# A change to a kernel

A Trainium2 kernel in Tile for eight cores. Each change is traced through the code before it is run; then its result is given, and at the end why.

## The inputs

From the reference program:

~~~python
D_MODEL = 1024
BATCH = 1
SEQ = 512
DEPTH = 2
HEAD_DIM = 64
SB_HEADS = 8
SB_WIDTH = SB_HEADS * HEAD_DIM
CONV_CH = 512
CONV_WIDTH = 3
ATT_HEADS = 16
KV_HEADS = 4
GQA_REP = ATT_HEADS // KV_HEADS
ATT_WIDTH = ATT_HEADS * HEAD_DIM
KV_WIDTH = KV_HEADS * HEAD_DIM
IDX_HEADS = 8
IDX_DIM = 64
TOPK_MAX = 256
REL_BUCKETS = 32
REL_MAX_DIST = 128
FFN_HIDDEN = ((-(-8 * D_MODEL // 3) + 255) // 256) * 256
QBLOCK = 128
EPS = 1e-6
N_EVEN = (DEPTH + 1) // 2
N_ODD = DEPTH // 2
EVEN_IN = 3 * SB_WIDTH + 3 * CONV_CH
ODD_IN = ATT_WIDTH + 2 * KV_WIDTH + IDX_HEADS * IDX_DIM + IDX_DIM + IDX_HEADS
kernel_name = "hybrid_stickbreak_shortconv_dsa_block"
_drawn_inputs = setup_float32
def setup_float32(seed: int = 0) -> dict:
    key = jax.random.key(0)
    ks = jax.random.split(key, 14)
    f32 = jnp.float32
    nrm = lambda k, shape, fan_in: jax.random.normal(k, shape, f32) * fan_in ** -0.5
    return {
        'x': jax.random.normal(ks[0], (BATCH, SEQ, D_MODEL), f32),
        'norm_mix': 1.0 + 0.01 * jax.random.normal(ks[1], (DEPTH, D_MODEL), f32),
        'norm_ffn': 1.0 + 0.01 * jax.random.normal(ks[2], (DEPTH, D_MODEL), f32),
        'ev_w_in': nrm(ks[3], (N_EVEN, D_MODEL, EVEN_IN), D_MODEL),
        'ev_conv_w': nrm(ks[4], (N_EVEN, CONV_WIDTH, CONV_CH), CONV_WIDTH),
        'ev_w_out': nrm(ks[5], (N_EVEN, SB_WIDTH + CONV_CH, D_MODEL), SB_WIDTH + CONV_CH),
        'od_w_in': nrm(ks[6], (N_ODD, D_MODEL, ODD_IN), D_MODEL),
        'od_q_gain': 1.0 + 0.01 * jax.random.normal(ks[7], (N_ODD, HEAD_DIM), f32),
        'od_k_gain': 1.0 + 0.01 * jax.random.normal(ks[8], (N_ODD, HEAD_DIM), f32),
        'od_w_out': nrm(ks[9], (N_ODD, ATT_WIDTH, D_MODEL), ATT_WIDTH),
        'rel_bias': 0.5 * jax.random.normal(ks[10], (REL_BUCKETS, ATT_HEADS), f32),
        'ffn_w_gate': nrm(ks[11], (DEPTH, D_MODEL, FFN_HIDDEN), D_MODEL),
        'ffn_w_up': nrm(ks[12], (DEPTH, D_MODEL, FFN_HIDDEN), D_MODEL),
        'ffn_w_down': nrm(ks[13], (DEPTH, FFN_HIDDEN, D_MODEL), FFN_HIDDEN),
    }
def setup_float32(seed=0):
    import zlib
    import numpy as np
    out = dict(_drawn_inputs(seed))
    spreads = {}
    factors = {'norm_mix': 3.191,
     'norm_ffn': 12.887,
     'od_q_gain': 48.44,
     'od_k_gain': 54.881,
     'rel_bias': 8.0}
    for name, (base, spread) in spreads.items():
        noise = np.random.default_rng([zlib.crc32(name.encode()), seed]).standard_normal(out[name].shape)
        drawn = base * np.exp(spread * noise) if base else spread * noise
        out[name] = __import__('jax').numpy.asarray(drawn.astype(out[name].dtype))
    for name, factor in factors.items():
        out[name] = (out[name] * factor).astype(out[name].dtype)
    return out
def setup_inputs():
    return {k: jnp.asarray(v).astype(jnp.bfloat16) for k, v in setup_float32(0).items()}
~~~

## The kernel

This version passes the check below. Parts that the changes do not touch are left out, as marked.

~~~python
import math
import numpy as np
import ml_dtypes
from contextlib import ExitStack
import concourse.bass as bass
from concourse import mybir
AF = mybir.ActivationFunctionType
ALU = mybir.AluOpType
AX = mybir.AxisListType
BF = mybir.dt.bfloat16
F16 = mybir.dt.float16
F32 = mybir.dt.float32
G = [list(range(8))]
CORE = ("core_a", "core_b", "hbm")
NEG = -1.0e30
EPS = 1e-6
ROUNDS = 7
HEADS = [(gp * 8 + r, gp * 8 + 4 + r) for gp in range(2) for r in range(4)]
LNEXP = "natural_log_exp_and_others"
def input_shard_spec():
    return {
        "ev_conv_w": (None, None, CORE),
        "ffn_w_gate": (None, None, CORE),
        "ffn_w_up": (None, None, CORE),
        "ffn_w_down": (None, CORE, None),
    }
def _bucket_of(dist):
    d = np.maximum(dist, 1).astype(np.float32)
    large = 16 + (np.log(d / np.float32(16)) / np.float32(math.log(8.0)) * np.float32(16)).astype(np.int32)
    large = np.minimum(large, 31)
    return np.where(dist < 16, dist, large)
def _consts():
    i = np.arange(128)
    same = (i[:, None] % 64) == (i[None, :] % 64)
# ... lines 35 to 52 left out
    same = ((i[:, None] % 64) == (i[None, :] % 64)).astype(float)
# ... lines 54 to 64 left out
def kernel(tc, ins, outs):
# ... lines 66 to 77 left out
    with es:
        W = es.enter_context(tc.sbuf_pool(name="w", bufs=1))
        A = es.enter_context(tc.sbuf_pool(name="a", bufs=1))
        P = es.enter_context(tc.psum_pool(name="p", bufs=1))
        D = es.enter_context(tc.tile_pool(name="d", bufs=1, space=bass.MemoryType.DRAM))
        pid = nc.sync.partition_id()
        def ps(tag, shape=None, dt=F32):
            return P.tile(shape or [128, 512], dt, name="ps_" + tag, tag=tag)
        def sb(name, shape, dt=BF, tag=None):
            return A.tile(shape, dt, name=name, tag=tag or name)
        def fit(name, tag, cap, shape, dt=BF):
            t = A.tile([128, cap], dt, name=name, tag=tag)
            n = math.prod(shape[1:])
            ap = t[0:shape[0], 0:n]
            if len(shape) == 3:
                ap = ap.rearrange("p (a b) -> p a b", a=shape[1])
            elif len(shape) == 4:
                ap = ap.rearrange("p (a b c) -> p a b c", a=shape[1], b=shape[2])
            return ap
        pin = tc.keep_in_program_order
        def pin_pool():
            sends = [i for i in nc.cur_bb.bb.instructions if "RemoteDMA" in type(i).__name__]
            if len(sends) > 1:
                tc.add_manual_dep(sends[-1], sends[-2].name,
                                  mybir.DependencyInfo(mybir.DependencyClass.NoSync, mybir.DependencyReason.DATA), reason="send order")
        def coll(o, i, **kw):
            with tc.collective(replica_groups=G, shared_outs=[o], sems=1) as cc:
                inc = cc.remote_dma_broadcast_einops(o, i, remote_sem=cc.sems[0], **kw)
                cc.wait_inc(cc.sems[0], inc, acquire=[o])
        tc.keep_in_program_order(nc.scalar.preload_act_table_set(LNEXP))
        xn = [fit(f"xn{i}", f"og{i}", 1024, [128, 1024]) for i in range(4)]
        ident_t = W.tile([128, 128], BF, name="ident")
        nc.gpsimd.dma_start(out=ident_t[:], in_=ident_d[:, :])
        ident = ident_t[:]
        gsrc = W.tile([32, 128], BF, name="gsrc")
        nc.scalar.dma_start(out=gsrc[0:16, :], in_=ins["norm_mix"].rearrange("l (k p) -> (l k) p", p=128))
        nc.scalar.dma_start(out=gsrc[16:32, :], in_=ins["norm_ffn"].rearrange("l (k p) -> (l k) p", p=128))
        for t in range(4):
            nc.sync.dma_start(out=xn[t][:], in_=x[0, t * 128:(t + 1) * 128, :])
        w0 = W.tile([128, 4096], BF, name="w0", tag="bias")[:, 0:3072].rearrange("p (k s c) -> p k s c", k=8, s=6)
        win = ins["ev_w_in"]
        for slot, sec in ((0, 0), (1, 3), (2, 1), (3, 4), (4, 2), (5, 5)):
            nc.sync.dma_start(
                out=w0[:, :, slot, :],
                in_=win[0, :, bass.ds(pid * 64 + sec * 512, 64)].rearrange("(k p) c -> p k c", p=128))
        C = W.tile([128, 2304], BF, name="C")
        nc.sync.dma_start(out=C[:, 0:384], in_=cst_d[:, 0:384])
        tri, m8, cmask, ones, block, anti, pairT, same, pairn = (C[:, 128 * k:128 * (k + 1)] for k in range(9))
        carry = C[:, 2176:2304]
        sel = C[:, 1152:2176].rearrange("p (h c m) -> p h c m", h=2, c=4)
        cw = W.tile([128, 3], BF, name="cw")
        xo = A.tile([128, 1024], BF, name="xo", tag="qs")[0:64]
        for c in range(4):
            nc.sync.dma_start(out=xo[16 * c:16 * c + 16, :], in_=x[0, bass.ds(pid * 16 + 128 * c, 16), :])
        nc.sync.dma_start(out=C[:, 384:1152], in_=cst_d[:, 384:1152])
        wo0 = W.tile([128, 8, 1024], BF, name="wo0", tag="wo")
        for hf in range(2):
            for q4 in range(4):
                nc.sync.dma_start(out=wo0[hf * 64:(hf + 1) * 64, 2 * q4:2 * q4 + 2, :],
                                  in_=ins["ev_w_out"][0, hf * 512 + q4 * 128:hf * 512 + (q4 + 1) * 128, :].rearrange("(c p) n -> p c n", p=64))
        wg = W.tile([128, 8, 384], BF, name="wg")
        wu = W.tile([128, 8, 384], BF, name="wu")
        wd = W.tile([128, 3, 1024], BF, name="wd")
# ... lines 141 to 143 left out
        def load_up(l, ks=range(4)):
            for k in ks:
                for t_, nm in ((wg, "ffn_w_gate"), (wu, "ffn_w_up")):
                    nc.sync.dma_start(out=t_[:, 2 * k:2 * k + 2, 0:352], in_=ins[nm][l, k * 256:(k + 1) * 256, :].rearrange("(k p) c -> p k c", p=128))
        def load_down(l):
            for k in range(2):
                nc.sync.dma_start(out=wd[:, k, :], in_=ins["ffn_w_down"][l, k * 128:(k + 1) * 128, :])
            nc.sync.dma_start(out=wd[0:96, 2, :], in_=ins["ffn_w_down"][l, 256:352, :])
        cm = W.tile([64, 512], BF, name="cm")
        for c in range(4):
            nc.sync.dma_start(out=cm[16 * c:16 * c + 16, :], in_=causal_d[bass.ds(pid * 16 + 128 * c, 16), :])
        load_up(0, (0, 1))
        cstf = W.tile([128, 258 + 3 * ROUNDS], F32, name="cstf")
        qkg = W.tile([128, 2], BF, name="qkg")
        rb = W.tile([32, 16], BF, name="rb")
        oh = W.tile([32, 512], BF, name="oh")
# ... lines 160 to 166 left out
        w1 = W.tile([128, 8, 2120], BF, name="w1")
        wid = W.tile([128, 8, 2, 64], BF, name="wid")
        gate_d = D.tile([8, 64], BF, name="gate_d")
        def after(n, ap, keep=lambda i: i):
            g = keep(nc.sync.dma_start(out=gate_d[n:n + 1, 0:ap.shape[1]], in_=ap))
            return tc.issue_after(g.ins)
        epsb = W.tile([128, 1], F32, name="epsb")
        nc.vector.memset(epsb[:], EPS)
        warm = W.tile([128, 512], BF, name="warm")
        nc.vector.memset(warm[:], 0.0)
        def warmup(n, lhsT=None, rhs=None, tag="t1"):
            pw_ = ps(tag)
            for _ in range(n):
                nc.tensor.matmul(pw_[:] if lhsT is None else pw_[0:lhsT.shape[1], :], lhsT if lhsT is not None else warm[:, 0:128], rhs if rhs is not None else warm[:], start=True, stop=True)
        mm = lambda *a, **k: pin(nc.tensor.matmul(*a, **k))
        act = lambda *a, **k: pin(nc.scalar.activation(*a, **k))
        dve = nc.vector
        ss = A.tile([128, 4], F32, name="ss")
        lnv = A.tile([128, 4], F32, name="lnv")
        rs = A.tile([128, 4], F32, name="rs")
        ptb = [[ps("z%d" % (2 * h + k), [128, 4, 256], BF) for k in range(2)] for h in range(2)]
        xTh = [A.tile([128, 8, 256], BF, name=f"xT{h}", tag=("xT", "xTb")[h]) for h in range(2)]
        pw0 = ps("t1")
        def square(t, eng):
            junk = sb("junk%d" % (t % 2), [128, 1024], BF, tag=("hl", "hr")[t % 2])
            if eng == 0:
                act(junk[:], xn[t][:], AF.Square, accum_out=ss[:, t:t + 1])
            else:
                pin(dve.scalar_tensor_tensor(out=junk[:], in0=xn[t][:], scalar=1.0, in1=xn[t][:],
                                             op0=ALU.mult, op1=ALU.mult, accum_out=ss[:, t:t + 1]))
        def fill0(n):
            for _ in range(n):
                mm(pw0[:], warm[:, 0:128], warm[:], start=True, stop=True)
        def turn_x(t):
            h, o = divmod(t, 2)
            for kt in range(8):
                pin(nc.tensor.transpose(ptb[h][kt // 4][:, kt % 4, o * 128:(o + 1) * 128], xn[t][:, kt * 128:(kt + 1) * 128], ident))
        def copy_x(h, kt, eng):
            src, g = ptb[h][kt // 4][:, kt % 4, :], gT[:, kt:kt + 1]
            if eng == 0:
                act(xTh[h][:, kt, :], src, AF.Copy, scale=g)
            else:
                pin(dve.tensor_scalar_mul(xTh[h][:, kt, :], src, g))
        fill0(6)
# ... lines 211 to 213 left out
        gT = W.tile([128, 32], F32, name="gT")
# ... lines 215 to 217 left out
        rhi = A.tile([128, 4], BF, name="rhi")
        rlo = A.tile([128, 4], BF, name="rlo")
        R = sb("R", [128, 512], F32, tag="x1")
        half = lambda h: slice(256 * h, 256 * h + 256)
        def row_scale(h):
            c_ = slice(2 * h, 2 * h + 2)
            act(lnv[:, c_], ss[:, c_], AF.Ln, bias=epsb[:], scale=1.0 / 1024)
            act(rs[:, c_], lnv[:, c_], AF.Exp, scale=-0.5)
        def split_scale(h):
            c_ = slice(2 * h, 2 * h + 2)
            pin(dve.tensor_copy(rhi[:, c_], rs[:, c_]))
            pin(dve.tensor_tensor(out=rlo[:, c_], in0=rs[:, c_], in1=rhi[:, c_], op=ALU.subtract))
        def spread_scale(h):
            pR = ps("z0", [128, 256])
            for t in range(2):
                for k, r_ in enumerate((rhi, rlo)):
                    mm(pR[:, t * 128:(t + 1) * 128], r_[:, 2 * h + t:2 * h + t + 1].to_broadcast([128, 128]), ident, start=k == 0, stop=k == 1)
            return pR
        kts = (4, 5, 6, 7, 0, 1, 2, 3)
        def proj(pp, slots, h, part=slice(0, 8)):
            for kt in kts[part]:
                mm(pp, w0[:, kt, slots, :], xTh[h][:, kt, :], start=kt == kts[0], stop=kt == kts[-1])
# ... lines 240 to 242 left out
        for kt in range(8):
            copy_x(0, kt, 0 if kt < 4 else 1)
        row_scale(0)
        square(2, 0)
# ... lines 247 to 253 left out
        pA0 = ps("b0", [128, 256])
        proj(pA0[:], slice(0, 2), 0)
        pR = spread_scale(0)
        square(3, 0)
        row_scale(1)
        act(R[:, half(0)], pR[:], AF.Copy)
        pA1 = ps("z3", [128, 256])
        proj(pA1[:], slice(0, 2), 1, slice(0, 4))
        pB0 = ps("b1", [128, 256])
        proj(pB0[:], slice(2, 4), 0)
        proj(pA1[:], slice(0, 2), 1, slice(4, 8))
        AT = A.tile([128, 512], BF, name="AT")
        BT = A.tile([128, 512], BF, name="BT")
        CV = A.tile([128, 512], BF, name="CV", tag="catR")
        gg = A.tile([128, 512], BF, name="gg")
        yy = fit("yy", "fsum0", 512, [128, 512], F32)
        cwf = A.tile([128, 3], F32, name="cwf")
        h_ = slice(64, 128)
        def scaled(dst, src, h):
            pin(dve.tensor_tensor(out=dst[:, half(h)], in0=src[:], in1=R[:, half(h)], op=ALU.mult))
        def gate(h):
            pin(dve.tensor_tensor(out=gg[h_, half(h)], in0=BT[h_, half(h)], in1=CV[h_, half(h)], op=ALU.mult))
        def conv0(h):
            if h:
                act(yy[h_, half(h)], gg[h_, half(h)], AF.Copy, scale=cwf[h_, 2:3])
            else:
                pin(dve.tensor_scalar_mul(yy[h_, half(h)], gg[h_, half(h)], cwf[h_, 2:3]))
        def conv(h, eng):
            a, b = 256 * h, 256 * h + 256
            for k in (1, 2):
                a_ = max(a, k)
                pin(dve.scalar_tensor_tensor(out=yy[h_, a_:b], in0=gg[h_, a_ - k:b - k], scalar=cwf[h_, 2 - k:3 - k], in1=yy[h_, a_:b], op0=ALU.mult, op1=ALU.add))
            pin(eng.tensor_tensor(out=cat4[h_, 2 * h:2 * h + 2], in0=own(AT[h_])[:, 2 * h:2 * h + 2], in1=own(yy[h_])[:, 2 * h:2 * h + 2], op=ALU.mult))
        cat = A.tile([128, 512], BF, name="cat")
        own = lambda ap: ap.rearrange("p (c s f) -> p c s f", c=4, s=8)
        cat4 = cat[:].rearrange("p (s c f) -> p c s f", s=8, c=4)
        split_scale(1)
# ... lines 291 to 293 left out
        pB1 = ps("z2", [128, 256])
        proj(pB1[:], slice(2, 4), 1)
        pC0 = ps("t0", [128, 256])
        proj(pC0[:], slice(4, 6), 0, slice(0, 4))
        act(R[:, half(1)], pR[:], AF.Copy)
        pin(nc.scalar.preload_act_table(AF.Softplus))
# ... lines 300 to 314 left out
        pin(dve.tensor_tensor(out=later[1][:], in0=spt[2][:, 128:256], in1=spt[3][:], op=ALU.add))
        pin(dve.tensor_tensor(out=later[0][:, 0:128], in0=spt[1][:, 128:256], in1=spt[2][:, 0:128], op=ALU.add))
        pin(dve.tensor_tensor(out=later[0][:, 128:256], in0=spt[1][:, 256:384], in1=later[1][:], op=ALU.add))
        proj(pC0[:], slice(4, 6), 0, slice(4, 8))
        scaled(CV, pC0, 0)
        gate(0)
        conv0(0)
        pC1 = ps("b1", [128, 256])
        proj(pC1[:], slice(4, 6), 1)
        scaled(CV, pC1, 1)
        gate(1)
        wts = {}
        for b in (3, 2, 1, 0):
            if b == 0:
# ... lines 329 to 331 left out
                vS0 = A.tile([128, 4, 64], BF, name="vS0")
# ... lines 333 to 354 left out
        xoT = A.tile([128, 8, 64], BF, name="xoT")
        pin(dve.tensor_copy(xoT[:], pxo[:]))
        ebf = W.tile([16, 1024], BF, name="ebf")
# ... lines 358 to 360 left out
        ed = D.tile([16, 1024], BF, name="ed")
# ... lines 362 to 364 left out
        catR = A.tile([128, 8, 64], BF, name="catR")
        coll(catR[:], cat[:].rearrange("p (s f) -> p s f", s=8), rearrange="R p S f -> S p R f")
        warmup(1, lhsT=cat[:, 0:128], tag="z1")
        def count(rows):
            return len(range(64)[rows])
        class Norm:
            def __init__(self, gcol, name):
                self.gcol, self.name = gcol, name
                self.pn = ps("t1", [128, 64])
                self.xg = sb("xg", [128, 8, 64], F32)
                self.sq = sb("sq", [128, 8, 64], BF)
            def feed(self, xt, kts=(0, 8), rows=slice(0, 64), mm=True, gain=True):
                (a, b) = kts
                pin(nc.scalar.activation(self.sq[:, a:b, rows], xt[:, a:b, rows], AF.Square))
                if mm:
                    self.sums(kts, rows)
                if gain:
                    self.gain(xt, kts, rows)
            def gain(self, xt, kts=(0, 8), rows=slice(0, 64), eng=None, to=None):
                (a, b) = kts
                pin((eng or nc.vector).tensor_tensor(out=(self.xg if to is None else to)[:, a:b, rows], in0=xt[:, a:b, rows],
                                            in1=gT[:, self.gcol + a:self.gcol + b].unsqueeze(2).to_broadcast([128, b - a, rows.stop - rows.start]), op=ALU.mult))
            def sums(self, kts, rows):
                for kt in range(*kts):
                    self.last = nc.tensor.matmul(self.pn[:, rows], ones, self.sq[:, kt, rows], start=kt == 0, stop=kt == 7, skip_group_check=True)
                    pin(self.last)
            def rstd(self, parts=(slice(0, 64),), k=0):
                if k == 0:
                    self.l = sb("nl", [128, 64], F32)
                    self.r = sb("nr", [128, 64], F32)
                rows = parts[k]
                nc.scalar.activation(self.l[:, rows], self.pn[:, rows], AF.Ln, bias=epsb[:], scale=1.0 / 1024)
                return nc.scalar.activation(self.r[:, rows], self.l[:, rows], AF.Exp, scale=-0.5)
            def apply(self, h, kts=(0, 8), rows=slice(0, 64)):
                (a, b) = kts
                return nc.vector.tensor_tensor(out=h, in0=self.xg[:, a:b, rows],
                                        in1=self.r[:, rows].unsqueeze(1).to_broadcast([128, b - a, count(rows)]), op=ALU.mult)
        def out_proj(w_, a_, tags, xres, xout, gcol, name, parts, RC, l):
            spans = ((0, 4), (4, 7), (7, 8))
            def stages(hs, send, spread_r):
                nm = Norm(gcol, name)
                first = [i for i, r in enumerate(RC) if parts[0].start <= r.start < parts[0].stop]
                def project(k, j):
                    a, b = spans[j]
                    po = ps(tags[k][j], [128, b - a, 32])
                    for ct in range(a, b):
                        for c in range(8):
                            pin(nc.tensor.matmul(po[:, ct - a, :], w_()[:, c, ct * 128:(ct + 1) * 128], a_(k, c), start=c == 0, stop=c == 7))
                    return po
                def residual(k, j, po):
                    a, b = spans[j]
                    pin(nc.vector.tensor_tensor(out=xout[:, a:b, parts[k]], in0=po[:], in1=xres[:, a:b, parts[k]], op=ALU.add))
                    nm.feed(xout, kts=spans[j], rows=parts[k], gain=False, mm=False)
                def raw(a, b):
                    pin(nc.vector.tensor_tensor(out=hs[0][:, a:b, :], in0=xout[:, a:b, RC[0]],
                                                in1=gT[:, gcol + a:gcol + b].unsqueeze(2).to_broadcast([128, b - a, count(RC[0])]), op=ALU.mult))
                for j in range(3):
                    residual(0, j, project(0, j))
                    if j != 1:
                        raw(*((0, 4), (), (4, 8))[j])
                        send(0, j // 2)
                for i in first[1:]:
                    nm.gain(xout, rows=RC[i])
                po = project(1, 0)
                nm.sums((0, 8), parts[0])
                pin(nm.rstd(parts, 0))
                residual(1, 0, po)
                for i in first[1:]:
                    pin(nm.apply(hs[i][:], rows=RC[i]))
                    send(i)
                spread_r(nm.r[:, RC[0]])
                if l == 0:
                    with after(6, hs[1][0:1, 0, 0:12]):
                        load_down(0)
                for j in (1, 2):
                    residual(1, j, project(1, j))
                def late():
                    nm.sums((0, 8), parts[1])
                    nm.gain(xout, rows=parts[1])
                    pin(nm.rstd(parts, 1))
                    pin(nc.scalar.preload_act_table(AF.Silu))
                    for i in range(len(RC)):
                        if i not in first:
                            pin(nm.apply(hs[i][:], rows=RC[i]))
                            send(i)
                    if l == 0:
                        with after(1, hs[-1][0:1, 0, 0:12]):
                            nc.sync.dma_start(out=cstf[:], in_=cstf_d[:, :])
                            for k in range(4):
                                nc.sync.dma_start(out=w1[:, 2 * k:2 * k + 2, 1536:2120], in_=w1v[:, 2 * k:2 * k + 2, 1536:2120])
                            nc.sync.dma_start(out=ed[:], in_=ebf[:])
                return late
            return stages
        x1 = A.tile([128, 8, 64], F32, name="x1")
        def ffn(RC, l, stages, more, back, steps, sems, outs_):
            NR = len(RC)
            hs = [fit(f"hs{l}_{i}", f"hs{i}", 160, [128, 8, count(rows)]) for i, rows in enumerate(RC)]
            halls = [fit(f"hall{l}_{i}", f"hall{i}", 1280, [128, 8, 8 * count(rows)] if i else [128, 2, 8, 4 * count(rows)]) for i, rows in enumerate(RC)]
            n0 = count(RC[0])
            rall = A.tile([128, 8, n0], F32, name=f"rall{l}")
            with tc.collective(replica_groups=G, shared_outs=[t[:] for t in halls] + outs_ + [rall[:]], sems=NR + sems + 2) as cc:
                def spread_r(r):
                    inc = cc.remote_dma_broadcast_einops(rall[:], r, remote_sem=cc.sems[NR + sems], repeat="R p f -> S p R f")
                    pin_pool()
                    cc.wait_inc(cc.sems[NR + sems], inc, acquire=[rall[:]])
                def send(i, k=None):
                    to, src = (halls[i], hs[i]) if i else (halls[0][:, k], hs[0][:, 4 * k:4 * k + 4, :])
                    sem = cc.sems[NR + sems + 1 if k else i]
                    inc = cc.remote_dma_broadcast_einops(to, src.rearrange("p k f -> p (k f)"), remote_sem=sem, repeat="R p f -> S p R f")
                    pin_pool()
                    cc.wait_inc(sem, inc, acquire=[to])
                late = stages(hs, send, spread_r)
                hds = {}
                def front(i):
                    n = count(RC[i])
                    pg = ps(("b0", "z0")[i % 2], [128, 3, 8 * n])
                    pu = ps(("b1", "z1")[i % 2], [128, 3, 8 * n])
                    for m in range(3):
                        for pp, w_ in ((pg, wg), (pu, wu)):
                            for kt in range(8):
                                pin(nc.tensor.matmul(pp[:, m, :], w_[:, kt, m * 128:(m + 1) * 128], halls[i][:, :, kt * n:(kt + 1) * n] if i else halls[0][:, kt // 4, :, kt % 4 * n:(kt % 4 + 1) * n], start=kt == 0, stop=kt == 7))
                        if i == 0 and m == 0:
                            late()
                            more(cc, halls)
                    sg = fit(f"sgl{l}_{i}", f"sg{i % 2}", 480, [128, 3, 8 * n], F32)
                    if i == 0:
                        scale = rall[:].rearrange("p r f -> p (r f)").unsqueeze(1).to_broadcast([128, 3, 8 * n])
                        pin(nc.vector.tensor_tensor(out=sg[:], in0=pg[:], in1=scale, op=ALU.mult))
                        pin(nc.scalar.activation(sg[:], sg[:], AF.Silu))
                        pin(nc.gpsimd.tensor_tensor(out=sg[:], in0=sg[:], in1=scale, op=ALU.mult))
                    else:
                        pin(nc.scalar.activation(sg[:], pg[:], AF.Silu))
                    hd = fit(f"hid{l}_{i}", f"hid{i % 2}", 480, [128, 3, 8 * n])
                    pin(nc.vector.tensor_tensor(out=hd[:], in0=pu[:], in1=sg[:], op=ALU.mult))
                    hds[i] = hd
                for step, i in steps:
                    if step == "front":
                        front(i)
                    elif step == "back":
                        back(cc, i, hds[i])
                    else:
                        step(cc, i)
        def down(part, hd, n, tags, act_only=False):
            per = 1024 // (8 * n) // 2
            per = min(per, 8 // len(tags)) if len(tags) > 2 else per
            ct = k = 0
            while ct < 8:
                c1 = min(ct + per, 8)
                pd = ps(tags[k % len(tags)], [128, c1 - ct, 8 * n])
                for c in range(ct, c1):
                    for m in range(3):
                        pin(nc.tensor.matmul(pd[:, c - ct, :], wd[:, m, c * 128:(c + 1) * 128], hd[:, m, :], start=m == 0, stop=m == 2))
                dst, src = part(ct, c1, pd)
                if k % 2 == 0 or act_only:
                    cp = nc.scalar.activation(dst, src, AF.Copy)
                else:
                    cp = nc.vector.tensor_copy(dst, src)
                pin(cp)
                ct, k = c1, k + 1
        x2 = A.tile([128, 8, 64], F32, name="x2")
        RC0 = (slice(0, 12), slice(12, 32), slice(32, 52), slice(52, 64))
        NR = len(RC0)
        xb = A.tile([128, 8, 64], BF, name="xb", tag="x3b")
        recs = [fit(f"rec0_{i}", f"rec{i}", 1280, [128, 8, 8 * count(r)]) for i, r in enumerate(RC0)]
        nm1 = []
        def more0(cc, halls):
            pass
        bias = W.tile([128, 4096], BF, name="bias", tag="bias")[:].rearrange("p (k c) -> p k c", k=8)
        def back0(cc, i, hd):
            n = count(RC0[i])
            part = fit(f"part0_{i}", f"part{i}", 1280, [128, 8, 8, n])
            down(lambda c, d, pd: (part[:, :, c:d, :], pd[:].rearrange("p c (s f) -> p s c f", s=8)), hd, n,
                 ("b0", "b1", "z0", "z3") if i == NR - 1 else ("z2", "z3"))
            if i != 2:
                with after((2, 4, 0, 5)[i], part[0:1, 0, 7 if i else 0, 0:12]):
                    if i == 0:
                        for k in range(4):
                            nc.sync.dma_start(out=w1[:, 2 * k:2 * k + 2, 1024:1536], in_=w1v[:, 2 * k:2 * k + 2, 1024:1536])
                    for k in ((0, 1), (2, 3, 4, 5), (), (6, 7))[i]:
                        nc.sync.dma_start(out=w1[:, k, 0:1024], in_=w1v[:, k, 0:1024])
            inc = cc.remote_dma_broadcast_einops(recs[i][:], part[:].rearrange("p s c f -> p s (c f)"), remote_sem=cc.sems[NR + i], rearrange="R p S f -> S p R f")
            cc.wait_inc(cc.sems[NR + i], inc, acquire=[recs[i][:]])
# ... lines 547 to 552 left out
        def total0(cc, i):
# ... lines 554 to 557 left out
            if i < 1:
                psum = fit(f"fsum{i}", f"fsum{i}", 512, [128, 8, n], F32)
                pin(nc.vector.tensor_reduce(out=psum[:].rearrange("p c f -> p (c f)"), in_=recs[i][:].rearrange("p s f -> p f s"), op=ALU.add, axis=AX.X))
            else:
                psum = ps(("z2", "t0", "z1")[i - 1], [128, 8, n])
                for s in range(8):
# ... lines 564 to 566 left out
            if i != 2:
                rows = slice(RC0[2].start, 64) if i == 3 else rows
                nm1[0].gain(x2, rows=rows, to=xb)
                nm1[0].gain(x2, rows=rows, eng=nc.gpsimd)
        def sums0(cc, i):
            nm1[0].sums((0, 8), slice(RC0[1].start, 64) if i else RC0[0])
        def fill(n):
            def f(cc, tag):
                wps = ps(tag)
                for _ in range(n):
                    pin(nc.tensor.matmul(wps[:], warm[:, 0:128], warm[:], start=True, stop=True))
            return f
        halves = (slice(0, 32), slice(32, 64))
        ffn(RC0, 0, out_proj(lambda: wo0, lambda k, c: catR[:, c, halves[k]], (("b0", "b1", "z0"), ("z1", "z2", "z3")), xoT, x1, 16, "h0", halves, RC0, 0),
            more0, back0,
            [("front", 0), ("front", 1), ("back", 0), ("front", 2), ("back", 1), (total0, 0), ("front", 3), (sums0, 0), ("back", 2), ("back", 3),
# ... lines 583 to 586 left out
        h1 = A.tile([128, 8, 64], BF, name="h1")
        qi = A.tile([128, 4, 128], BF, name="qi")
        qb = A.tile([128, 8, 128], BF, name="qb")
        nc.gpsimd.memset(qi[:], 0.0)
        nc.gpsimd.memset(qb[:], 0.0)
        gq = W.tile([128, 2], F32, name="gq")
        kiT = A.tile([128, 64], BF, name="kiT")
        kiA = A.tile([128, 8, 64], BF, name="kiA")
        kA = fit("kA", "xT", 4096, [128, 8, 128])
        vD = D.tile([8, 64, 256], BF, name="vD")
        vS = A.tile([128, 4, 256], BF, name="vS")
        kn = A.tile([128, 128], BF, name="kn")
        kc = A.tile([128, 128], F32, name="kc")
        vO = A.tile([64, 256], BF, name="vO")
        wsel = A.tile([128, 4], F32, name="wsel")
        dwt = A.tile([128, 4, 128], BF, name="dwt")
        dwn = A.tile([128, 4, 128], BF, name="dwn")
# ... lines 604 to 607 left out
        rmx = A.tile([128, 2], F32, name="rmx")
        thr = A.tile([128, ROUNDS, 2], F32, name="thr")
        rg = A.tile([128, 1], F32, name="rg")
        offs = A.tile([128, ROUNDS * 3], F32, name="offs")
        base = A.tile([128, 2], F32, name="base")
        klim = A.tile([128, 2], F32, name="klim")
        nc.gpsimd.memset(klim[:, 0:1], 384.0)
        nc.gpsimd.memset(klim[:, 1:2], 256.0)
        pre = A.tile([128, ROUNDS, 2], F32, name="pre")
        cnt = A.tile([128, ROUNDS, 2], F32, name="cnt")
        cnd = A.tile([128, ROUNDS, 2], BF, name="cnd")
        at = A.tile([128, 2, 8, 32], BF, name="at")
        nmx = A.tile([128, 8], F32, name="nmx")
        mm = lambda *a, **k: pin(nc.tensor.matmul(*a, **k))
        act = lambda *a, **k: pin(nc.scalar.activation(*a, **k))
        dve = nc.vector
        def dummies(n, tag):
            pw_ = ps(tag) if isinstance(tag, str) else tag
            for _ in range(n):
                mm(pw_[:], warm[:, 0:128], warm[:], start=True, stop=True)
        with tc.collective(replica_groups=G, shared_outs=[kiA[:], kA[:], vD[:]], sems=3) as cc:
# ... lines 629 to 636 left out
            r2 = A.tile([128, 2], F32, name="r2")
# ... lines 638 to 642 left out
            with after(3, kiA[0:1, 0, 0:16]):
                nc.sync.dma_start(out=C[:, 1152:2304], in_=cst_d[:, 1152:2304])
                wo1 = W.tile([128, 8, 1024], BF, name="wo1", tag="wo")
                for h2 in range(2):
                    if h2:
                        for gp in range(2):
                            for h in range(8):
                                ew = bass.AP(ed[:].tensor, (gp * 8 + h) * 1024, [[1, 16], [128, 4], [1, 624]])
                                nc.sync.dma_start(out=bias[16 * h:16 * h + 16, 4 * gp:4 * gp + 4, :], in_=ew[:, :, bass.ds(112 - pid * 16, 512)])
                    for q4 in range(2):
                        r0 = HEADS[4 * q4][h2] * 64
                        for q2 in range(2):
                            nc.sync.dma_start(out=wo1[h2 * 64:(h2 + 1) * 64, 4 * q4 + 2 * q2:4 * q4 + 2 * q2 + 2, :],
                                              in_=ins["od_w_out"][0, r0 + q2 * 128:r0 + (q2 + 1) * 128, :].rearrange("(c p) n -> p c n", p=64))
            for h2 in range(2):
# ... lines 658 to 665 left out
            for h2 in range(2):
                s = slice(64 * h2, 64 * h2 + 64)
                pin(dve.tensor_scalar(out=wsel[s, :], in0=pwv[s, :, h2], scalar1=r2[s, 1:2], scalar2=sc_, op0=ALU.mult, op1=ALU.mult))
            for k in range(2):
                for s in (slice(0, 64), slice(64, 128)):
                    act(qi[s, 2 * k:2 * k + 2, s], pqi[k][s], AF.Copy)
            for hp in range(4):
# ... lines 673 to 680 left out
            def q_proj(n):
                for _ in range(min(n, len(groups))):
                    j, h2 = groups.pop(0)
                    c0 = HEADS[j][h2] * 64
                    for kt in range(8):
                        mm(pq[h2 * 64:h2 * 64 + 64, j * 64:(j + 1) * 64], w1[:, kt, c0:c0 + 64], h1[:, kt, :], start=kt == 0, stop=kt == 7)
            rls = []
            for hp in range(4):
# ... lines 689 to 691 left out
                if hp % 2 == 0:
                    act(rl[:], pdt[:], AF.Relu)
                else:
                    pin(dve.tensor_scalar_max(rl[:], pdt[:], 0.0))
                rls.append(rl)
            def score(p_, w_, hp, first=False):
                return mm(p_[:], w_[:, hp, :], rls[hp][:], start=first, stop=hp == 3, skip_group_check=True)
# ... lines 699 to 719 left out
            def bias_mm(c, gps_, tag):
                w = 128 * (c + 1)
                pl = lgp[c] = ps(tag, [128, len(gps_), w])
                flat = pl[:].rearrange("p a b -> p (a b)")
                if len(gps_) > 1:
                    mm(flat, warm[:, 0:128], warm[:, 0:2 * w], start=True, stop=False, skip_group_check=True)
                for k, gp in enumerate(gps_):
                    lg[c, gp] = pl[:, k, :]
                    mm(lg[c, gp], anti, bias[:, 4 * gp + 3 - c, 0:w], start=len(gps_) == 1, stop=False, skip_group_check=True)
            def qk_mm(c, gps_):
                for gp in gps_:
                    mm(lg[c, gp], qb[:, 4 * gp + c, :], kA[:, :, gp * 64:(gp + 1) * 64].rearrange("p r (c f) -> p c r f", c=4)[:, 0:c + 1],
                       start=False, stop=c == 0, skip_group_check=True)
            def mask_mm(c, gps_, m, last):
                w = 128 * (c + 1)
                for gp in gps_:
                    mm(lg[c, gp][:, 0:min(w, 256)], sel[:, 1, c, :], m[:, 0:min(w, 256)], start=False, stop=last, skip_group_check=True)
                    if w > 256:
                        mm(lg[c, gp][:, 256:w], sel[:, 0, c, :], m[:, 0:w - 256], start=False, stop=last, skip_group_check=True)
            psk = []
            def cut_scores(h):
                if h == 0:
                    psk.append(ps("t0", [128, 256]))
                s, c_ = slice(64 * h, 64 * h + 64), slice(256 - 256 * h, 512 - 256 * h)
                mm(psk[0][s, :], pairT[0:64, s], cm[:, c_], start=True, stop=False, skip_group_check=True)
                for hp in range(4):
                    mm(psk[0][s, :], dwt[:, hp, s], rls[hp][:, c_], start=False, stop=hp == 3, skip_group_check=True)
            jd = sb("jd", [128, 512], BF, tag="AT")
            ja = sb("ja", [128, 512], BF, tag="BT")
            stp = lambda r: offs[:, 2 * ROUNDS + r:1 + 2 * ROUNDS + r]
            pnn = ps("t1", [128, ROUNDS])
            for r in range(ROUNDS):
                act(ja[:], psc[:], AF.Sign, scale=-1.0, bias=thr[:, r, 1:2], accum_out=cnt[:, r, 1:2])
                pin(dve.tensor_scalar(out=jd[:], in0=sca, scalar1=thr[:, r, 0:1], scalar2=None, op0=ALU.is_lt, op1=ALU.add, accum_out=cnt[:, r, 0:1]))
                pin(dve.tensor_tensor(out=cnd[:, r, :], in0=cnt[:, r, :], in1=klim[:], op=ALU.is_le))
                mm(pnn[:, r:r + 1], same, cnd[:, r, 0:1], start=True, stop=False, skip_group_check=True)
                mm(pnn[:, r:r + 1], same, cnd[:, r, 1:2], start=False, stop=True, skip_group_check=True)
                pin(dve.tensor_scalar_add(pre[:, r, :], offs[:, 2 * r:2 + 2 * r], thr[:, r, 0:1]))
                if r + 1 < ROUNDS:
                    pin(dve.scalar_tensor_tensor(out=thr[:, r + 1, :], in0=pnn[:, r:r + 1].to_broadcast([128, 2]), scalar=stp(r), in1=pre[:, r, :], op0=ALU.mult, op1=ALU.add))
                if r == 0:
                    act(hsq[:, 0:128], pkk[:], AF.Square)
                    act(kc[:], pkk[:], AF.Copy, scale=gq[:, 1:2])
                    q_proj(3)
                    psk_ = ps("z2", [128, 128])
                    mm(psk_[:], block, hsq[:, 0:128], start=True, stop=True)
                    q_proj(4)
                elif r == 1:
                    q_proj(4)
                    act(hl[:, 0:128], psk_[:], AF.Ln, bias=epsb[:], scale=1.0 / 64)
                    act(hr[:, 0:128], hl[:, 0:128], AF.Exp, scale=-0.5)
                    pin(nc.gpsimd.tensor_tensor(out=kn[:], in0=kc[:], in1=hr[:, 0:128], op=ALU.mult))
                    inc = cc.remote_dma_broadcast_einops(kA, kn[:], remote_sem=cc.sems[1], repeat="R p f -> S p R f")
                    pin_pool()
                    cc.wait_inc(cc.sems[1], inc, acquire=[kA])
                elif r == 2:
                    act(hsq[:], pq[:], AF.Square)
                    act(qs[:, 0:256], pq[:, 0:256], AF.Copy)
                    pss = ps("z2", [128, 512])
                    mm(pss[:], block, hsq[:], start=True, stop=True)
                    pv = ps("z1", [64, 256])
                    for kt in range(6):
                        mm(pv[:], h1[:, kt, :], w1[:, kt, 1280:1536], start=kt == 0, stop=False)
                elif r == 3:
                    act(hl[:], pss[:], AF.Ln, bias=epsb[:], scale=1.0 / 64)
                    for kt in range(6, 8):
                        mm(pv[:], h1[:, kt, :], w1[:, kt, 1280:1536], start=False, stop=kt == 7)
                    cut_scores(0)
                    dummies(1, "z0")
                elif r == 4:
                    act(hr[:], hl[:], AF.Exp, scale=-0.5)
                    act(qs[:, 256:512], pq[:, 256:512], AF.Copy)
                    for gp in range(2):
                        for h2 in range(2):
                            s = slice(h2 * 64, h2 * 64 + 64)
                            v4 = lambda ap: ap[s, gp * 256:(gp + 1) * 256].rearrange("p (r c f) -> p c r f", r=4, c=4)
                            pin(nc.gpsimd.tensor_tensor(out=qb[s, gp * 4:gp * 4 + 4, s].rearrange("p c (r f) -> p c r f", r=4), in0=v4(qs), in1=v4(hr), op=ALU.mult))
                    cut_scores(1)
                    dummies(1, "z0")
                elif r == 5:
                    act(vO[:], pv[:], AF.Copy)
                    inc = cc.remote_dma_broadcast_einops(vD[:], vO[:], remote_sem=cc.sems[2], repeat="R p f -> S R p f")
                    pin_pool()
                    cc.wait_inc(cc.sems[2], inc, acquire=[vD[:]])
                    for q in range(8):
                        vload = nc.sync.dma_start(out=vS[16 * q:16 * q + 16, :, :], in_=vD[q].rearrange("(c f) n -> f c n", c=4))
                    bias_mm(3, (0,), "z0")
                    bias_mm(2, (0,), "z2")
                    bias_mm(3, (1,), "z1")
                    bias_mm(2, (1,), "b0")
            pin(dve.scalar_tensor_tensor(out=base[:], in0=pnn[:, ROUNDS - 1:ROUNDS].to_broadcast([128, 2]), scalar=stp(ROUNDS - 1), in1=pre[:, ROUNDS - 1, :], op0=ALU.mult, op1=ALU.add))
        with tc.issue_after(vload.ins):
            load_up(1)
            load_down(1)
        qk_mm(3, (0,))
        qk_mm(2, (0,))
        qk_mm(3, (1,))
        qk_mm(2, (1,))
        lo_, hi_ = base[:, 0:1], base[:, 1:2]
        psk = psk[0]
        ul = sb("ul", [128, 256], BF)
        ee = sb("ee", [128, 256], BF)
        cu = sb("cu", [128, 256], F16)
        vv = sb("vv", [128, 256], BF)
        cts = A.tile([128, 2], F32, name="cts")
        ctb = A.tile([128, 2], BF, name="ctb")
        room = A.tile([128, 1], F32, name="room")
        prm = ps("t1", [128, 1])
        pin(dve.tensor_scalar(out=ul[:], in0=psk[:], scalar1=lo_, scalar2=None, op0=ALU.is_lt, op1=ALU.add, accum_out=cts[:, 0:1]))
        pin(dve.scalar_tensor_tensor(out=ee[:], in0=psk[:], scalar=hi_, in1=ul[:], op0=ALU.is_lt, op1=ALU.subtract, accum_out=cts[:, 1:2]))
        act(ctb[:], cts[:], AF.Copy)
        mask_mm(3, (0, 1), ul, False)
        mask_mm(2, (0,), ul, False)
        mm(prm[:], same, ctb[:, 0:1], start=True, stop=False, skip_group_check=True)
        mm(prm[:], carry, ctb[:, 1:2], start=False, stop=True, skip_group_check=True)
        mask_mm(2, (1,), ul, False)
        pin(dve.tensor_tensor_scan(out=cu[:, ::-1], data0=ee[:, ::-1], data1=warm[:, 0:256], initial=0.0, op0=ALU.add, op1=ALU.add))
        pin(dve.tensor_scalar(out=room[:], in0=prm[:], scalar1=-1.0, scalar2=384.0, op0=ALU.mult, op1=ALU.add))
        pin(dve.scalar_tensor_tensor(out=vv[:], in0=cu[:], scalar=room[:], in1=ee[:], op0=ALU.is_le, op1=ALU.mult))
        bias_mm(1, (0, 1), "z3")
        mask_mm(3, (0, 1), vv, True)
        mask_mm(2, (0, 1), vv, True)
        qk_mm(1, (0, 1))
        prs, pts, pat = {}, {}, [ps("b1", [128, 2, 4, 32]), None]
        def r_max(c):
            if c < 2:
                pair = lgp[c][:]
                pin(dve.tensor_reduce(out=nmx[:, 2 * c:2 * c + 2], in_=pair, op=ALU.max, axis=AX.X, negate=True))
            else:
                for gp in range(2):
                    q = 2 * c + gp
                    pin(dve.reduce_max(out=nmx[:, q:q + 1], in_=lg[c, gp], axis=AX.X, negate=True))
        def expo(c, gp):
            q, w = 2 * c + gp, 128 * (c + 1)
            prs[q] = fit(f"pr{q}", ("part", "rec")[gp] + str(c), 1280, [128, w])
            act(prs[q], lg[c, gp], AF.Exp, bias=nmx[:, q:q + 1])
        units = [[(3, 0)], [(3, 1)], [(2, 0)], [(2, 1)], [(1, 0), (1, 1)], [(0, 0), (0, 1)]]
        def turn(u, tag):
            n = units[u][0][0] + 1
            pts[u] = ps(tag, [128, len(units[u]) * n, 128], BF)
            for j, (c, gp) in enumerate(units[u]):
                for kt in range(n):
                    pin(nc.tensor.transpose(pts[u][:, j * n + kt, :], prs[2 * c + gp][:, kt * 128:(kt + 1) * 128], ident))
        def spread(u):
            n = len(units[u]) * (units[u][0][0] + 1)
            prT[u] = A.tile([128, n, 128], BF, name=f"prT{u}", tag="prT%d" % (u % 4))
            pin(dve.tensor_copy(prT[u][:], pts[u][:]))
        def apply_v(u):
            for j, (c, gp) in enumerate(units[u]):
                n = c + 1
                for h2 in range(2):
                    s = slice(h2 * 64, h2 * 64 + 64)
                    g = 2 * gp + h2
                    for d in range(2):
                        dst = (low[:, d] if c < 2 else pat[d])[s, gp, :, 16 * (c % 2):16 * (c % 2) + 16]
                        for kt in range(n):
                            mm(dst, ones[:, 0:64] if d else vS[:, kt, g * 64:(g + 1) * 64], prT[u][:, j * n + kt, s],
                               start=kt == 0, stop=kt == n - 1, skip_group_check=True)
        lden = fit("lden", "hl", 512, [128, 2, 8, 32], F32)
        rden = fit("rden", "hr", 512, [128, 2, 8, 32], F32)
        def inverse(k, sums):
            act(lden[:, k], sums.rearrange("p a b c -> p (a b) c"), AF.Ln)
            act(rden[:, k], lden[:, k], AF.Exp, scale=-1.0)
        def settle(k, vals):
            pin(dve.tensor_tensor(out=at[:, k], in0=vals.rearrange("p a b c -> p (a b) c"), in1=rden[:, k], op=ALU.mult))
        prT = {}
        r_max(3)
        expo(3, 0)
        expo(3, 1)
        mask_mm(1, (0, 1), ul, False)
        mask_mm(1, (0, 1), vv, True)
        bias_mm(0, (0, 1), "t0")
        qk_mm(0, (0, 1))
        r_max(2)
        expo(2, 0)
        expo(2, 1)
        turn(0, "t1")
        spread(0)
        pat[1] = ps("z0", [128, 2, 4, 32])
        turn(1, "z1")
        r_max(1)
        expo(1, 0)
        expo(1, 1)
        spread(1)
        turn(2, "z2")
        apply_v(0)
        spread(2)
        turn(3, "t1")
        r_max(0)
        expo(0, 0)
        expo(0, 1)
        spread(3)
        apply_v(1)
        apply_v(2)
        turn(4, "z1")
        spread(4)
        apply_v(3)
        inverse(0, pat[1][:])
        turn(5, "z2")
        spread(5)
        low = ps("b0", [128, 2, 2, 4, 32])
        apply_v(4)
        settle(0, pat[0][:])
        apply_v(5)
        inverse(1, low[:, 1])
        settle(1, low[:, 0])
        x3b = A.tile([128, 8, 64], BF, name="x3b", tag="x3b")
        x3r = A.tile([128, 8, 64], BF, name="x3r")
        RC1 = (slice(48, 64), slice(32, 48), slice(16, 32), slice(0, 16, 2), slice(1, 16, 2))
        NR1 = len(RC1)
        recf = [fit(f"recf{i}", f"rec{i}", 1280, [128, 8, 8 * count(r)]) for i, r in enumerate(RC1)]
        outg = [fit(f"outg{i}", f"og{i}", 1024, [8 * count(r), 8, 128]) for i, r in enumerate(RC1)]
        lastp, outd = [], {}
        x3 = A.tile([128, 8, 64], F32, name="x3", tag="x1")
        def more1(cc, halls):
            pin(nc.vector.tensor_copy(x3b[:], x3[:]))
            inc = cc.remote_dma_broadcast_einops(x3r[:], x3b[:], remote_sem=cc.sems[3 * NR1], rearrange="R p S f -> S p R f")
            pin_pool()
            cc.wait_inc(cc.sems[3 * NR1], inc, acquire=[x3r[:]])
        def back1(cc, i, hd):
            n = count(RC1[i])
            part = fit(f"part1_{i}", f"part{i}", 1280, [128, 8, 8 * n])
            lastp[:] = [part]
            if i in (1, 2):
                for q in ((2,), (3, 4))[i - 1]:
                    x3c[q] = A.tile([128, 8 * count(RC1[q])], BF, name=f"x3c{q}")
                    pin(nc.vector.tensor_copy(x3c[q][:].rearrange("p (r f) -> p r f", r=8), x3r[:, :, RC1[q]]))
            down(lambda c, d, pd: (part[:, c:d, :], pd[:]), hd, n,
                 ("z2", "z0", "z1", "b0") if i == NR1 - 1 else ("z3", "z2"), act_only=i in (1, 2, 3))
            inc = cc.remote_dma_broadcast_einops(recf[i][:], part[:], remote_sem=cc.sems[NR1 + i], rearrange="R p S f -> S p R f")
            cc.wait_inc(cc.sems[NR1 + i], inc, acquire=[recf[i][:]])
            pin_pool()
        tots, x3c = {}, {}
        def total1(cc, i):
            n = count(RC1[i])
            fs = A.tile([128, 8 * n], F32, name=f"fsm{i}")
            tots[i] = A.tile([128, 8 * n], BF, name=f"tot{i}")
            pin(nc.vector.tensor_reduce(out=fs[:], in_=recf[i][:].rearrange("p s f -> p f s"), op=ALU.add, axis=AX.X))
            pin(nc.vector.tensor_tensor(out=tots[i][:].rearrange("p (r f) -> p r f", r=8), in0=fs[:].rearrange("p (r f) -> p r f", r=8), in1=x3r[:, :, RC1[i]], op=ALU.add))
        def fin1(cc, i):
            n = count(RC1[i])
            pf = ps(("t0", "t1")[i % 2], [8 * n, 128])
            if i in tots:
                pin(nc.tensor.matmul(pf[:], tots[i][:], ident, start=True, stop=True))
            else:
                pin(nc.tensor.matmul(pf[:], x3c[i][:], ident, start=True, stop=False))
                for s in range(8):
                    pin(nc.tensor.matmul(pf[:], recf[i][:, s, :], ident, start=False, stop=s == 7))
            fo = A.tile([8 * n, 128], BF, name=f"fo{i}")
            if i == 1:
                pin(nc.scalar.activation(fo[:], pf[:], AF.Copy))
            else:
                pin(nc.vector.tensor_copy(fo[:], pf[:]))
            inc = cc.remote_dma_broadcast_einops(outg[i][:], fo[:], remote_sem=cc.sems[2 * NR1 + i], repeat="R p f -> S p R f")
            cc.wait_inc(cc.sems[2 * NR1 + i], inc, acquire=[outg[i][:]])
            pin_pool()
            c, step = RC1[i].start // 16, RC1[i].step or 1
            dst = out[0, 128 * c:128 * c + 128, :].rearrange("(p g) n -> g p n", g=step)[RC1[i].start % 16]
            outd[i] = lambda r: pin(nc.sync.dma_start(out=dst[r], in_=outg[i][r].rearrange("p s c -> p (s c)")))
            outd[i](slice(0, 48) if i == 1 else slice(0, 8 * n))
        def store1(cc, i):
            with after(7, lastp[0][0:1, 4, 0:16], pin):
                outd[i](slice(48, 128))
        ffn(RC1, 1, out_proj(lambda: wo1, lambda k, c: at[:, k, c, :], (("z1", "z3", "t0"), ("z2", "b1", "z0")), x2, x3, 24, "h2", halves[::-1], RC1, 1),
            more1, back1,
            [("front", 0), ("front", 1), ("back", 0), (total1, 0), ("front", 2), ("back", 1), (fin1, 0), ("front", 3), ("back", 2), (total1, 1), ("back", 3), (fin1, 1), ("front", 4),
             (fin1, 2), ("back", 4), (store1, 1), (fin1, 3), (fill(3), "z3"), (fin1, 4)],
            2 * NR1 + 1, [t[:] for t in recf] + [t[:] for t in outg] + [x3r[:]])
~~~

## The check

Each version is built for the chip and then run in the instruction-level simulator with its race detector on. The run must end, and the outputs must be finite and agree with the reference within bounds. A version can fail by a data race, a semaphore race, a deadlock, NaN or inf, wrong values, a read of memory that it has not written, or a refusal by the build. The simulator fills memory that was never written with NaN and refuses most reads of bytes that still belong to an earlier tile. Tile gives a tile its slot at its first write; tiles of one tag take their slots in the order in which the code first writes them, while other ready work may be reordered; a deadlock over slots is found when the kernel is built.

## Change 1, to the kernel above

~~~diff
--- before.py
+++ after.py
@@ -925,7 +925,7 @@
         settle(1, low[:, 0])
         x3b = A.tile([128, 8, 64], BF, name="x3b", tag="x3b")
         x3r = A.tile([128, 8, 64], BF, name="x3r")
-        RC1 = (slice(48, 64), slice(32, 48), slice(16, 32), slice(0, 16, 2), slice(1, 16, 2))
+        RC1 = (slice(48, 64), slice(32, 48), slice(16, 32), slice(0, 12), slice(12, 16))
         NR1 = len(RC1)
         recf = [fit(f"recf{i}", f"rec{i}", 1280, [128, 8, 8 * count(r)]) for i, r in enumerate(RC1)]
         outg = [fit(f"outg{i}", f"og{i}", 1024, [8 * count(r), 8, 128]) for i, r in enumerate(RC1)]
@@ -973,13 +973,17 @@
             inc = cc.remote_dma_broadcast_einops(outg[i][:], fo[:], remote_sem=cc.sems[2 * NR1 + i], repeat="R p f -> S p R f")
             cc.wait_inc(cc.sems[2 * NR1 + i], inc, acquire=[outg[i][:]])
             pin_pool()
-            c, step = RC1[i].start // 16, RC1[i].step or 1
-            dst = out[0, 128 * c:128 * c + 128, :].rearrange("(p g) n -> g p n", g=step)[RC1[i].start % 16]
-            outd[i] = lambda r: pin(nc.sync.dma_start(out=dst[r], in_=outg[i][r].rearrange("p s c -> p (s c)")))
-            outd[i](slice(0, 48) if i == 1 else slice(0, 8 * n))
+            c, f0 = RC1[i].start // 16, RC1[i].start % 16
+            dst = out[0, 128 * c:128 * c + 128, :].rearrange("(r f) n -> r f n", f=16)[:, f0:f0 + n]
+            def store(a, b):
+                o, g = dst[a:b], outg[i][a * n:b * n].rearrange("p s c -> p (s c)")
+                pin(nc.sync.dma_start(out=o.rearrange("r f n -> (r f) n") if n == 16 else o,
+                                      in_=g if n == 16 else g.rearrange("(r f) n -> r f n", f=n)))
+            outd[i] = store
+            store(0, 3 if i == 1 else 8)
         def store1(cc, i):
             with after(7, lastp[0][0:1, 4, 0:16], pin):
-                outd[i](slice(48, 128))
+                outd[i](3, 8)
         ffn(RC1, 1, out_proj(lambda: wo1, lambda k, c: at[:, k, c, :], (("z1", "z3", "t0"), ("z2", "b1", "z0")), x2, x3, 24, "h2", halves[::-1], RC1, 1),
             more1, back1,
             [("front", 0), ("front", 1), ("back", 0), (total1, 0), ("front", 2), ("back", 1), (fin1, 0), ("front", 3), ("back", 2), (total1, 1), ("back", 3), (fin1, 1), ("front", 4),
~~~

### Trace

1. The diff, in order.
- Hunk 1: `RC1[3]`, `RC1[4]` change from `slice(0,16,2)`, `slice(1,16,2)` to `slice(0,12)`, `slice(12,16)`. Counts go from 16,16,16,8,8 to 16,16,16,12,4. This touches tags `hs3/4`, `hall3/4`, `part3/4`, `rec3/4`, `og3/4`, `sg`, `hid`, the tiles `x3c3/4`, `fo3/4`, and the PSUM tiles of `front`, `down`, `fin1`.
- Hunk 2a: `dst` becomes a three-dimensional view `[8, n, 1024]` of `out`.
- Hunk 2b: the lambda becomes `store(a, b)` in units of source cores, and for n != 16 the `outg` tile is split on its partition axis.
- Hunk 2c: `store1` calls `outd[1](3, 8)`.

2. Do the new row sets cover the tokens? The local columns are 48..63, 32..47, 16..31, 0..11 and 12..15, which is 64 columns, each once. `first` for `parts[0] = slice(32,64)` is i = 0, 1, as before. `late` sends i = 2, 3, 4 with `nm.apply(hs[i][:], rows=RC[i])`. `sums` and `gain` fill `pn` and `xg` for all of 0..31, and `rstd(parts, 1)` fills `nr` for the same columns, so every source is written. The `apply` shapes are [128,8,12] and [128,8,4], which `count` supplies to the broadcast.

3. Do the SBUF views fit their caps? `hs3`: 8*12 = 96 of 160. `hall3`: 8*96 = 768 of 1280. `sg`, `hid`: 3*96 = 288 of 480. `part3`, `rec3`: 768 of 1280. The i = 4 views are 32, 256, 96 and 256. `og` keeps 8*128 = 1024 columns per partition. `x3c3` grows by 64 bytes per partition while `x3c4` shrinks by as much; `fo` stays 128 columns wide. Growth is negligible.

4. PSUM in `front`: for i = 3, [128,3,96] fp32 is 1152 bytes, within a bank. The tags are `z0`, `z1` for i = 3 and `b0`, `b1` for i = 4, unchanged.

5. PSUM in `down`. For i = 3, `per = 1024 // 96 // 2` = 5, so the pieces are ct 0..4 in `z3` and ct 5..7 in `z2`. The first is 5*96*4 = 1920 bytes, within 2048. Before, n = 8 gave one piece in `z3`; is the new `z2` use a slot cycle? Its earlier holder is the second and fourth pieces of `back` 2, each copied out by a pinned ACT instruction ahead of it. The next holder is `back` 4's first piece, after the copy of the i = 3 piece. No cycle. For i = 4, per = min(16, 2) = 2, four pieces in `z2, z0, z1, b0`, each [128,2,32]. `b0` held front 4's `pg`, read by Silu before `hid` exists, hence before these matmuls.

6. Exchange of partials. For i = 3 `part` is [128,8,96] and `recf[3]` is [128,8,96]; `rearrange="R p S f -> S p R f"` gives feature chunk S to core S. Columns come from `halls[3][:, :, kt*12:(kt+1)*12]`, order (r, f). `x3c[3]` is filled from `x3r[:, :, 0:12]` viewed `"p (r f) -> p r f"`, r = 8, also (r, f). The orders agree, and `more1` has acquired `x3r` earlier.

7. `fin1` for i = 3: `pf` is [96,128], from `x3c[3]` and eight `recf[3][:, s, :]`, each [128,96] as stationary operand, closed by `stop=s == 7`. For i = 4 it is [32,128]. `fo` and `outg` have 96 and 32 partitions. One start comes first in the bank, so accumulation is sound over its quadrants. Semaphore indices depend only on `NR1` = 5, unchanged.

8. Is the DRAM side right? Core r owns token 128c + 16r + f, from `x[0, bass.ds(pid * 16 + 128 * c, 16), :]`. `dst` is `"(r f) n -> r f n"` with f = 16, cut `[:, f0:f0+n]`. For i = 3, r = 7, f = 11 this is row 123; for i = 4, f0 = 12, r = 0 it is rows 12..15. The string's axis name `n` is not the Python value. All rows 0..127 are named once by the two stores.

9. The n = 16 path. For i = 1, `store(0, 3)` reads outg rows 0..47 and writes 48 rows; `outd[1](3, 8)` covers 48..127. The merge `"r f n -> (r f) n"` is contiguous because n = 16. Each `fin1` call makes its own closure with its own `dst`, `n` and `i`, so the deferred call has the right ones. The gate read `lastp[0][0:1, 4, 0:16]` lies in a [128,8,32] view, written by `down` 4.

10. The n != 16 path. `g.rearrange("(r f) n -> r f n", f=n)` splits partitions. For i = 3, `g` is 96 partitions by 1024 elements. The view is dim 0 of 8 entries stepping 12 partitions, dim 1 of 12 entries stepping one whole partition, dim 2 of 1024 elements. For i = 4 it is 8 entries stepping 4 and 4 stepping 1. No other SBUF operand of a printed plain DMA has such a second dim: `vS[16 * q:...]` is split on the DRAM side, and the former store kept `outg[i][r]` with partitions in dim 0.

11. Does a DMA follow dim 1 to another partition? The Trainium skill, page "DMA: Bandwidth & Descriptors", warns against an SBUF-side DMA pattern whose non-leading dim steps whole partitions: it builds and runs, but the partition is taken from dim 0 only and later steps run inside that partition's row. For r = 0, f = 0 the store reads partition 0 correctly. For r = 0, f = 1 it would stay in partition 0 and move on by a row, past the 1024 elements of `og3`, rather than read partition 1. For r = 7, f = 11 it would use partition 84 instead of 95.

12. Can something rescue it? The SBUF dims alone would fold back to 96 partitions by 1024, since 12 * 1 = 12 matches dim 0's step, and the DRAM side could keep its own split. No printed line folds them; the code passes the split view straight to `nc.sync.dma_start`. The warned form is therefore in the store of token rows 0..127 on every core. The page's exemption for a destination walked through a shape register does not concern a static source.

13. Weighing. Counts, tags, banks, semaphores and token mapping close. The one open place is the partition-split source of stores 3 and 4, met on every schedule if the view is taken as written. The expected result is finite bytes from a neighbouring tile written to output rows, thus wrong values. A refusal at the build or at the read is less likely, and a pass follows if the dims are folded or addressed flat.

Verdict before the run: it gives wrong values (chance of passing: 45 in 100).

### Result

The version read memory that it had not written, or went out of bounds.

~~~text
concourse.bass_interp.WorkerFailure: Worker process crashed during simulation: 1 (exit code 1), 2 (exit code 1), 4 (exit code 1), 5 (exit code 1), 6 (exit code 1), 7 (exit code 1), 8 (exit code 1)
Worker 1 raised ValueError: outg3_1788: access pattern [[12288, 8], [1, 12288]] at element offset 0, with 2-byte elements, spans bytes [0, 24576) of each partition, counted from the tensor's first byte there, but the tensor's bytes there are [0, 2048). On trn2 a run past the end does not wrap into the next partition: it lands on whatever is allocated after the tensor in the same one. Keep the access inside the tensor, or allocate one tensor that covers the whole range
(The other workers' errors are in this exception's `raised`, and on stderr.)
~~~

## Trying a fix

Step 11 found it. `outg3_1788` with `[[12288, 8], [1, 12288]]` is the 12-row split: 12 * 1024 = 12288 elements, 24576 bytes in one partition that holds 2048. `RC1[4]` has the same slip. Partitions must stay in dim 0, so each source core needs its own store.

~~~diff
--- before.py
+++ after.py
@@ -977,7 +977,10 @@
             dst = out[0, 128 * c:128 * c + 128, :].rearrange("(r f) n -> r f n", f=16)[:, f0:f0 + n]
             def store(a, b):
-                o, g = dst[a:b], outg[i][a * n:b * n].rearrange("p s c -> p (s c)")
-                pin(nc.sync.dma_start(out=o.rearrange("r f n -> (r f) n") if n == 16 else o,
-                                      in_=g if n == 16 else g.rearrange("(r f) n -> r f n", f=n)))
+                if n == 16:
+                    pin(nc.sync.dma_start(out=dst[a:b].rearrange("r f n -> (r f) n"),
+                                          in_=outg[i][a * n:b * n].rearrange("p s c -> p (s c)")))
+                else:
+                    for r in range(a, b):
+                        pin(nc.sync.dma_start(out=dst[r], in_=outg[i][r * n:(r + 1) * n].rearrange("p s c -> p (s c)")))
             outd[i] = store
             store(0, 3 if i == 1 else 8)
~~~

Each short store now takes 12 or 4 partitions in dim 0 and 1024 elements within a row, and `dst[r]` has the same shape. Rows 0 to 127 are still each written once. The cost is sixteen stores in place of two, all after the arrival of their `outg` tile. The `RC1[4]` path and the final values were hidden by the stop, but their counts and orders close on the code, so a pass is likely. Chance of passing: 88 in 100.

The patched version passed the check.

The pass confirms the twelve- and four-column sets end to end, on the simulator and not on a chip. The patch cures the fault. It gives up the single store per short set. "each source core needs its own store" is too strong: one store per f, with source rows stepping by n, would also keep partitions in dim 0, though no run shown tries it. The n = 16 path keeps its form, and no other printed store splits partitions.

## Why change 1 failed

The rule that decides the case is that an SBUF operand takes its partitions from dim 0 alone. The message states its consequence, that a run past the end does not wrap into the next partition, and the Trainium skill's page "DMA: Bandwidth & Descriptors" states the rule. Before the change, `outg[i][r]` kept partitions in dim 0, because the step of 2 in `RC1` left the striding to `dst`. That page, measured on trn2, says such a pattern builds, runs and reads what is allocated after the tensor, so on a chip wrong bytes would reach the output rows.

The trace in hindsight. Steps 10 and 11 reached the cause with correct numbers. Step 13 went wrong: it expected "finite bytes from a neighbouring tile" and called a refusal at the read "less likely". It assumed that the simulator would imitate the chip and run past the row. The simulator compares each access pattern with the tensor's own bytes in a partition, and multiplying out the dims after dim 0 would have shown the overrun that step 11 only described.

Step 12 left a rescue open by folding the SBUF dims to 96 partitions. The reported pattern folds only the inner two, and no printed line folds the outer two, so the 45 in 100 for a pass was too generous.

Step 5 speaks of "the second and fourth pieces of `back` 2". For n = 16, `per` is 1024 // 128 // 2 = 4, so there are two pieces, and only the second uses `z2`. Its conclusion stands.

The store for i = 4 had the same fault, 4 * 1024 * 2 = 8192 bytes against 2048, but the failing run did not show it. The patched version has neither, and its pass bears out the counts, column orders and token mapping of steps 2 to 8.

To carry over. When a store is changed to split an SBUF operand's partition axis into two dims, write out the [step, count] pairs and work out how many bytes the dims after dim 0 span. If the span runs past the tensor's row, the static access is out of bounds, and the chip would read past the row too.
